# Two-layer modulated transformer trunk with three attention head groups and paired FFNs

A Trainium2 kernel in Tile, and a series of changes to it. Each change is traced through the code, then its result is given.

For each of two layers the kernel runs `ffn`, `mixer` and `ffn` on 256 tokens held in `h[0]` and `h[1]`, and ends with a final norm. Most weights stream from one DRAM array into `raw` tiles in the order of the code, are split into a rounded part and a remainder, and are multiplied by three matmuls into the four `A` and four `B` banks of PSUM. `mixer` forms three groups of heads: A with distance biases, B from a compressed key and value, and C with a mask that keeps the 64 best index scores. Modulation vectors for later blocks are accumulated by `Ada` jobs between the other work. All semaphores are generated from the reads and writes of tiles, and each tag of the pools `wk` and `ps` has a fixed number of slots that its tiles share.

## The inputs

The reference program's inputs, by name, type and shape:

~~~text
x: float32 [1, 256, 1024]
c: float32 [1, 1024]
positions: int32 [1, 256]
rel_bias: float32 [32, 11]
ada_w: float32 [2, 1024, 9216]
ada_b: float32 [2, 9216]
norm_ffn1: float32 [2, 1024]
ffn1_w_gu: float32 [2, 1024, 5632]
ffn1_w_down: float32 [2, 2816, 1024]
norm_mix: float32 [2, 1024]
w_in: float32 [2, 1024, 3112]
mla_q_norm: float32 [2, 256]
mla_w_uq: float32 [2, 256, 480]
mla_kv_norm: float32 [2, 128]
mla_w_ukv: float32 [2, 128, 640]
idx_k_norm: float32 [2, 64]
w_out: float32 [2, 1024, 1024]
norm_ffn2: float32 [2, 1024]
ffn2_w_gu: float32 [2, 1024, 5632]
ffn2_w_down: float32 [2, 2816, 1024]
final_norm: float32 [1024]
~~~

## The kernel

This version passes the check below.

~~~python
from contextlib import ExitStack
import numpy as np
import concourse.bass as bass
import concourse.tile as tile
from concourse import mybir
from concourse._compat import with_exitstack
from concourse.masks import make_identity
F32 = mybir.dt.float32
F32R = mybir.dt.float32r
I32 = mybir.dt.int32
AF = mybir.ActivationFunctionType
ALU = mybir.AluOpType
PSUM = bass.MemoryType.PSUM
DRAM = bass.MemoryType.DRAM
P = 128
DEPTH = 2
D = 1024
KD = D // P
T = 256
NT = T // P
DFF = 2816
NB = DFF // 256
HD = 64
AH, BH, CH = 6, 5, 5
EPS = 1e-6
HP = 400
NEG = -1e30
TOPK = T // 4
IDXH = 8
QA, KA, VA, CQ, CKV, KR, QC, KC, VC, IQ, IK, IW = (
    0, 384, 768, 1152, 1408, 1536, 1568, 1888, 2208, 2528, 3040, 3104)
IN_W = 3112
G1W = 488
SH1, SC1, G1, SH2, SC2, G2, SH3, SC3, G3 = range(9)
MOD_COLS = (SH1, SC1, SH2, SC2, SH3, SC3)
NCOLS = 8 + DEPTH * 24 + DEPTH * len(MOD_COLS) * KD
ROPE_INV = [1.0, 0.5623413324356079, 0.3162277638912201, 0.17782793939113617,
            0.10000000149011612, 0.05623413249850273, 0.03162277489900589, 0.017782794311642647,
            0.009999999776482582, 0.005623413249850273, 0.003162277629598975, 0.0017782794311642647,
            0.0010000000474974513, 0.000562341301701963, 0.0003162277571391314, 0.00017782794020604342]
BUCKET_FIRST = [0, 1, 2, 3, 4, 5, 6, 7, 8, 9, 10, 11, 12, 13, 14, 15,
                16, 19, 21, 24, 27, 31, 35, 40, 46, 52, 59, 67, 77, 87, 99, 113]
def ada_unit(l, v, i):
    return ("kc", "ada_w", l, (2 * i, 2 * i + 2), [(v * D, D)])
def gu_unit(name, l, b, side):
    if b == 0:
        return ("kc", name, l, (4 * side, 4 * side + 4), [(0, 256), (DFF, 256)])
    return ("ck", name, l, (0, KD), [(side * DFF + b * 256, 256)])
def dn_unit(name, l, b):
    return ("kc", name, l, (2 * b, 2 * b + 2), [(0, D)])
def win_unit(l, kind, ks, segs):
    return (kind, "w_in", l, ks, segs)
def wo_unit(l, c0, c1):
    return ("rows", "w_out", l, (c0, c1), [(0, D)])
def up_unit(l, part):
    return ("up", part, l, None, None)
def unit_len(u):
    kind, name, l, ks, segs = u
    if kind == "up":
        return 2 * 480 if name == "uq" else 640
    if kind == "rows":
        return 2 * D
    return (ks[1] - ks[0]) * sum(n for _, n in segs)
def unit_data(u, inp):
    kind, name, l, ks, segs = u
    if kind == "up" and name == "uq":
        return inp["mla_w_uq"][l].reshape(2, P, 480).transpose(1, 0, 2).reshape(P, -1)
    if kind == "up":
        return inp["mla_w_ukv"][l].reshape(P, BH, 2, HD).transpose(0, 2, 1, 3).reshape(P, -1)
    w = inp[name][l]
    if kind == "rows":
        return np.concatenate([w[c * P:(c + 1) * P] for c in ks], axis=1)
    w = w[ks[0] * P:ks[1] * P]
    w = np.concatenate([w[:, c:c + n] for c, n in segs], axis=1)
    nk = ks[1] - ks[0]
    if kind == "kc":
        return w.reshape(nk, P, -1).transpose(1, 0, 2).reshape(P, -1)
    return w.reshape(nk, P, -1, P).transpose(1, 2, 0, 3).reshape(P, -1)
def g1_units(l):
    segs = [(CQ, 384), (IK, 64), (KR, 32), (IW, 8)]
    return [win_unit(l, "kc", (0, 4), segs), win_unit(l, "kc", (4, 8), segs)]
def g2_units(l):
    return [win_unit(l, "kc", (0, 4), [(IQ, 512)]), win_unit(l, "kc", (4, 8), [(IQ, 512)])]
def c_units(l):
    return [win_unit(l, "ck", (0, 8), [(QC, 256)]), win_unit(l, "ck", (0, 8), [(QC + 256, 256)]),
            win_unit(l, "ck", (0, 8), [(QC + 512, 256)]), win_unit(l, "kc", (0, 8), [(VC + 128, 192)])]
def a_units(l):
    return [win_unit(l, "ck", (0, 8), [(QA + P * j, P), (KA + P * j, P)]) for j in range(3)]
def av_units(l):
    return [win_unit(l, "kc", (0, 4), [(VA, 384)]), win_unit(l, "kc", (4, 8), [(VA, 384)])]
WO_ORDER = [(0, 1), (2, 3), (4, 5), (6, 7)]
class Stream:
    def __init__(self):
        self.units = []
    def add(self, u):
        self.units.append(u)
def spread(n, parts, i):
    return n * (i + 1) // parts - n * i // parts
@with_exitstack
def trunk(ctx, tc, stream, x, cols, rows, positions, rel_bias, ada_b, final_norm, onehot, addc, inv, out, order):
    nc = tc.nc
    V, S, G, PE, SY = nc.vector, nc.scalar, nc.gpsimd, nc.tensor, nc.sync
    cst = ctx.enter_context(tc.tile_pool(name="cst", bufs=1))
    wk = ctx.enter_context(tc.tile_pool(name="wk", bufs=2))
    ps = ctx.enter_context(tc.tile_pool(name="ps", bufs=4, space=PSUM))
    dr = ctx.enter_context(tc.tile_pool(name="dr", bufs=1, space=DRAM))
    off = [0]
    cnt = [0]
    def nm(s):
        cnt[0] += 1
        return f"{s}_{cnt[0]}"
    def load(u, tag="raw"):
        n = unit_len(u)
        if tag == "raw":
            t = wk.tile([P, 2048], F32, tag="raw", name=nm("raw"), bufs=3)
        else:
            t = x4(nm("up"))
        SY.dma_start(t[:, :n], stream[off[0]:off[0] + P * n].rearrange("(p n) -> p n", p=P))
        off[0] += P * n
        order.append(u)
        return t
    def x4(name, dt=F32):
        return wk.tile([P, D], dt, tag="x4", name=name, bufs=9)
    def split(src, big=False):
        n = src.shape[1]
        if big:
            hi, lo = x4(nm("xhi"), F32R), x4(nm("xlo"), F32R)
        else:
            hi = wk.tile([P, 1024], F32R, tag="hi", name=nm("hi"), bufs=6)
            lo = wk.tile([P, 1024], F32R, tag="lo", name=nm("lo"), bufs=6)
        S.copy(hi[:, :n], src)
        V.tensor_sub(lo[:, :n], src, hi[:, :n].bitcast(F32))
        return hi, lo
    def split_unit(t, n, big=False):
        h = n // 2
        return [split(t[:, 0:h], big), split(t[:, h:n], big)]
    def psB():
        return ps.tile([P, 512], F32, tag="B", name=nm("pb"))
    def psA():
        return ps.tile([P, 512], F32, tag="A", name=nm("pa"))
    def mm3(o, a, b, asl, bsl, first, last):
        ah, al = a
        bh, bl = b
        PE.matmul(o, ah[asl], bh[bsl], start=first, stop=False)
        PE.matmul(o, ah[asl], bl[bsl], start=False, stop=False)
        PE.matmul(o, al[asl], bh[bsl], start=False, stop=last)
    h = []
    for t in range(NT):
        ht = cst.tile([P, D], F32, name=f"h{t}")
        h.append(ht)
    colt = cst.tile([P, NCOLS], F32, name="colt")
    SY.dma_start(colt, cols)
    pos_i = cst.tile([P, NT], I32, name="pos_i")
    SY.dma_start(pos_i, positions)
    invt = cst.tile([P, 16], F32, name="invt")
    SY.dma_start(invt, bass.AP(tensor=inv.tensor, offset=inv.offset, ap=[[0, P], [1, 16]]))
    ident = cst.tile([P, P], F32, name="ident")
    make_identity(nc, ident)
    identr = cst.tile([P, P], F32R, name="identr")
    V.tensor_copy(identr, ident)
    ones_f = wk.tile([P, T], F32, tag="sil", name="ones_f")[:, 0:P]
    V.memset(ones_f, 1.0)
    ones_c = cst.tile([P, 1], F32, name="ones_c")
    V.memset(ones_c, 1.0)
    ones_r = cst.tile([P, P], F32R, name="ones_r")
    V.tensor_copy(ones_r, ones_f)
    mhalf = cst.tile([P, 4], F32, name="mhalf")
    V.memset(mhalf, -0.5)
    invn = cst.tile([P, 3], F32, name="invn")
    for i, w in enumerate((256, 128, 64)):
        V.memset(invn[:, i:i + 1], 1.0 / w)
    cond = cst.tile([P, KD], F32, name="cond")
    S.activation(cond, colt[:, 0:8], AF.Silu)
    def rsqrt(dst, src):
        G.tensor_tensor(dst, src, mhalf[:, :src.shape[1]], op=ALU.pow)
    cosf = cst.tile([P, NT, 32], F32, name="cosf")
    sinf = cst.tile([P, NT, 32], F32, name="sinf")
    def rope_tables():
        pos = cst.tile([P, NT], F32, name="pos")
        V.tensor_copy(pos, pos_i)
        a = cst.tile([P, NT, 16], F32, name="rt_a")
        k = cst.tile([P, NT, 16], F32, name="rt_k")
        kh = cst.tile([P, NT, 16], F32, name="rt_kh")
        kl = cst.tile([P, NT, 16], F32, name="rt_kl")
        for t in range(NT):
            V.tensor_scalar(a[:, t], invt, pos[:, t:t + 1], None, op0=ALU.mult)
        magic = 1.5 * 2.0 ** 23
        two_pi = 2.0 * np.pi
        def bits(v, n):
            e = np.floor(np.log2(abs(v)))
            q = 2.0 ** (e - n + 1)
            return float(np.round(v / q) * q)
        c1 = bits(two_pi, 11)
        c2 = bits(two_pi - c1, 11)
        c3 = float(np.float32(two_pi - c1 - c2))
        V.tensor_scalar(k, a, 1.0 / two_pi, None, op0=ALU.mult)
        V.tensor_scalar(k, k, magic, None, op0=ALU.add)
        V.tensor_scalar(k, k, -magic, None, op0=ALU.add)
        V.tensor_scalar(kh, k, 1.0 / 4096.0, None, op0=ALU.mult)
        V.tensor_scalar(kh, kh, magic, None, op0=ALU.add)
        V.tensor_scalar(kh, kh, -magic, None, op0=ALU.add)
        V.tensor_scalar(kh, kh, 4096.0, None, op0=ALU.mult)
        V.tensor_sub(kl, k, kh)
        for m, c in ((kh, c1), (kl, c1), (kh, c2), (kl, c2), (k, c3)):
            V.scalar_tensor_tensor(a, m, -c, a, op0=ALU.mult, op1=ALU.add)
        lim = 3.1415925
        V.tensor_scalar(a, a, lim, -lim, op0=ALU.min, op1=ALU.max)
        V.tensor_scalar(k, a, -1.0, None, op0=ALU.mult)
        V.tensor_tensor(kl, a, k, op=ALU.max)
        V.tensor_scalar(kl, kl, -1.0, float(np.pi / 2), op0=ALU.mult, op1=ALU.add)
        S.activation(sinf[:, :, 16:32], a, AF.Sin)
        S.activation(cosf[:, :, 0:16], kl, AF.Sin)
        V.tensor_copy(cosf[:, :, 16:32], cosf[:, :, 0:16])
        V.tensor_scalar(sinf[:, :, 0:16], sinf[:, :, 16:32], -1.0, None, op0=ALU.mult)
    nbias = AH + CH + 1
    biasm = cst.tile([P, nbias, T], F32, name="biasm")
    def bias_tables():
        rb = cst.tile([32, nbias], F32, name="rb")
        V.memset(rb, 0.0)
        G.dma_start(rb[:, 0:AH + CH], rel_bias)
        oh = wk.tile([P, D], F32, tag="tok", name="oh")
        G.dma_start(oh[0:32, 0:512], onehot)
        G.dma_start(oh[32:32 + nbias, 512:1024], addc)
        p = psB()
        PE.matmul(p[0:nbias, :], rb, oh[0:32, 0:512], start=True, stop=True)
        g = wk.tile([P, D], F32, tag="tok", name="gtab")
        G.dma_start(g[0:nbias, 512:1024], addc)
        V.tensor_add(g[0:nbias, 0:512], p[0:nbias, :], g[0:nbias, 512:1024])
        scr = dr.tile([nbias, 512], F32, name="scr")
        G.dma_start(scr, g[0:nbias, 0:512])
        flip = wk.tile([P, T], F32, tag="sil", name="flip")[:, 0:P]
        G.memset(flip, 0.0)
        G.affine_select(out=flip, in_=flip, compare_op=ALU.not_equal, fill=1.0, base=-(P - 1),
                        pattern=[[1, P]], channel_multiplier=1)
        src = scr[:, :]
        for q in range(nbias // 4):
            s = wk.tile([P, D], F32, tag="tok", name=nm("brev"))
            G.dma_start(s.rearrange("p (h j) -> p h j", h=4),
                         bass.AP(tensor=src.tensor, offset=src.offset + q * 4 * 512, ap=[[1, P], [512, 4], [1, T]]))
            for j in range(2):
                p = psB()
                PE.matmul(p, flip, s[:, j * 512:(j + 1) * 512], start=True, stop=True)
                V.tensor_copy(biasm[:, 4 * q + 2 * j:4 * q + 2 * j + 2, :], p.rearrange("p (h j) -> p h j", h=2))
    class Ada:
        def __init__(self, l, v):
            self.l, self.v, self.i = l, v, 0
            self.acc = None
        def step(self):
            l, v, i = self.l, self.v, self.i
            gate = v in (G1, G2, G3)
            if i == 0:
                self.acc = x4(nm("acc"))
                if gate:
                    G.memset(self.acc, 0.0)
                    G.dma_start(self.acc[0:1, :], ada_b[l:l + 1, v * D:(v + 1) * D])
            raw = load(ada_unit(l, v, i))
            for kk in range(2):
                k = 2 * i + kk
                src = raw[:, kk * D:(kk + 1) * D]
                if k == 0 and not gate:
                    V.tensor_scalar(self.acc, src, cond[:, 0:1], None, op0=ALU.mult)
                else:
                    V.scalar_tensor_tensor(self.acc, src, cond[:, k:k + 1], self.acc, op0=ALU.mult, op1=ALU.add)
            self.i += 1
            if self.i == 4:
                self.finish()
        def finish(self):
            l, v, acc = self.l, self.v, self.acc
            if v in (G1, G2, G3):
                hi, lo = split(acc)
                g = wk.tile([P, D], F32, tag="gate", name=nm("gate"), bufs=1)
                for j in range(2):
                    p = psB()
                    js = slice(j * 512, (j + 1) * 512)
                    PE.matmul(p, ones_r, hi[:, js], start=True, stop=False)
                    PE.matmul(p, ones_r, lo[:, js], start=False, stop=True)
                    S.activation(g[:, js], p, AF.Copy, scale=(1.0 if v == G2 else 0.5))
                mods[l, v] = g
                return
            p = psB()
            for k in range(KD):
                PE.matmul(p[:, k:k + 1], acc[:, k * P:(k + 1) * P], ones_c, start=True, stop=True)
            m = wk.tile([P, KD], F32, tag="modc", name=nm("modc"), bufs=8)
            b = MOD_COLS.index(v)
            b0 = 8 + DEPTH * 24 + (l * len(MOD_COLS) + b) * KD
            V.tensor_add(m, p[:, 0:KD], colt[:, b0:b0 + KD])
            if v in (SC1, SC2, SC3):
                s = {SC1: 0, SC2: 1, SC3: 2}[v]
                gc = colt[:, 8 + 24 * l + 8 * s:16 + 24 * l + 8 * s]
                V.scalar_tensor_tensor(m, m, 1.0, gc, op0=ALU.add, op1=ALU.mult)
            mods[l, v] = m
    mods = {}
    class Jobs:
        def __init__(self, jobs, parts):
            self.q = [Ada(*j) for j in jobs]
            self.n = 4 * len(jobs)
            self.parts, self.i = parts, 0
        def run(self):
            for _ in range(spread(self.n, self.parts, self.i)):
                self.q[0].step()
                if self.q[0].i == 4:
                    self.q.pop(0)
            self.i += 1
    def rstd_of(t, z):
        ss = wk.tile([P, 4], F32, tag="ss", name=nm("ss"), bufs=4)
        for j in range(2):
            js = slice(j * 512, (j + 1) * 512)
            S.activation(z[:, js], h[t][:, js], AF.Square, scale=1.0 / 32.0, accum_out=ss[:, j:j + 1])
        V.scalar_tensor_tensor(ss[:, 2:3], ss[:, 0:1], EPS, ss[:, 1:2], op0=ALU.add, op1=ALU.add)
        rsqrt(ss[:, 3:4], ss[:, 2:3])
        return ss[:, 3:4]
    def norm_a(t, bank=None):
        z = wk.tile([P, D], F32, tag="tok", name=nm("z"))
        r = rstd_of(t, z)
        pp = []
        for j in range(2):
            js = slice(j * 512, (j + 1) * 512)
            if j == 0:
                V.tensor_scalar(z[:, js], h[t][:, js], r, None, op0=ALU.mult)
            else:
                S.activation(z[:, js], h[t][:, js], AF.Copy, scale=r)
            p = (bank or psB)()
            for c in range(4):
                PE.transpose(p[:, c * P:(c + 1) * P], z[:, j * 512 + c * P:j * 512 + (c + 1) * P], ident)
            pp.append(p)
        return z, pp
    def norm_b(t, nT, z, pp, a, sh):
        for j in range(2):
            for c in range(4):
                k = 4 * j + c
                o = z[:, k * P:(k + 1) * P]
                if j == 0:
                    V.tensor_scalar(o, pp[j][:, c * P:(c + 1) * P], a[:, k:k + 1], sh[:, k:k + 1],
                                    op0=ALU.mult, op1=ALU.add)
                else:
                    S.activation(o, pp[j][:, c * P:(c + 1) * P], AF.Identity, bias=sh[:, k:k + 1], scale=a[:, k:k + 1])
            zz = z[:, j * 512:(j + 1) * 512].rearrange("p (c t) -> p c t", c=4)
            hs = nT[0][:, 4 * j:4 * j + 4, t * P:(t + 1) * P]
            S.copy(hs, zz)
            V.tensor_sub(nT[1][:, 4 * j:4 * j + 4, t * P:(t + 1) * P], zz, hs.bitcast(F32))
    def norm(l, vsc, vsh, early=None):
        nT = [wk.tile([P, KD, T], F32R, tag=f"nT{i}", name=nm("nT"), bufs=1) for i in range(2)]
        def one(t):
            with tc.high_priority(offset=HP):
                z, pp = norm_a(t) if early is None else early[t]
                norm_b(t, nT, z, pp, mods[l, vsc], mods[l, vsh])
        return nT, [lambda t=t: one(t) for t in range(NT)]
    def residual(t, j, acc, g):
        z = wk.tile([P, T * 2], F32, tag="rz", name=nm("rz"))
        js = slice(j * 512, (j + 1) * 512)
        with tc.high_priority(offset=HP):
            V.tensor_tensor(z, acc[t][j], g[:, js], op=ALU.mult)
            V.tensor_add(h[t][:, js], h[t][:, js], z)
    def rowacc(acc, t, js_, a, w, first, last):
        ts_ = slice(t * P, (t + 1) * P)
        for x, y in ((0, 0), (0, 1), (1, 0)):
            for j in js_:
                PE.matmul(acc[t][j], a[x][:, ts_], w[y][:, j * 512:(j + 1) * 512],
                          start=first and x + y == 0, stop=last and x == 1)
    def chunk_tile():
        return (wk.tile([P, T], F32R, tag="chh", name=nm("chh"), bufs=6),
                wk.tile([P, T], F32R, tag="chl", name=nm("chl"), bufs=6))
    def ffn(l, wgu, wdn, nT, norm_fns, jobs, gate_v, first=False):
        acc = [[None, None], [None, None]]
        skew = 2
        gu_units_, dn_units_, act = {}, {}, {}
        def get_gu(b):
            if b not in gu_units_:
                gg = split_unit(load(gu_unit(wgu, l, b, 0)), 2048)
                uu = split_unit(load(gu_unit(wgu, l, b, 1)), 2048)
                gu_units_[b] = (gg, uu)
            return gu_units_[b]
        def gu_mm(p, f):
            gg, uu = get_gu(f // 2)
            for w, o in ((gg[f % 2], 0), (uu[f % 2], 256)):
                for k in range(KD):
                    mm3(p[:, o:o + T], w, (nT[0][:, k], nT[1][:, k]), (slice(None), slice(k * P, (k + 1) * P)),
                        slice(None), k == 0, k == KD - 1)
        def gu_rows(t):
            p = psB()
            ws = [w for side in get_gu(0) for w in side]
            for k in range(KD):
                a = [n[:, k, t * P:(t + 1) * P] for n in nT]
                cs = slice((k % 2) * 512, (k % 2 + 1) * 512)
                mm3(p, a, ws[k // 2], slice(None), (slice(None), cs), k == 0, k == KD - 1)
            sil = wk.tile([P, T], F32, tag="sil", name=nm("sil"))
            S.activation(sil, p[:, 0:256], AF.Silu)
            pr = wk.tile([P, T], F32, tag="pr", name=nm("pr"))
            V.tensor_tensor(pr, sil, p[:, 256:512], op=ALU.mult)
            return pr
        def gu_act(p, f):
            sil = wk.tile([P, T], F32, tag="sil", name=nm("sil"))
            S.activation(sil, p[:, 0:256], AF.Silu)
            pr = wk.tile([P, T], F32, tag="pr", name=nm("pr"))
            V.tensor_tensor(pr, sil, p[:, 256:512], op=ALU.mult)
            ch = chunk_tile()
            S.copy(ch[0], pr)
            V.tensor_sub(ch[1], pr, ch[0].bitcast(F32))
            act[f] = ch
        def down(f, t, js_):
            rowacc(acc, t, js_, act[f], dn_units_[f // 2][f % 2], f == 0, f == 2 * NB - 1)
        for t in range(NT):
            norm_fns[t]()
        pr = [gu_rows(t) for t in range(NT)]
        for f in range(2):
            p = psB()
            for t in range(NT):
                PE.transpose(p[:, t * P:(t + 1) * P], pr[t][:, f * P:(f + 1) * P], ident)
            act[f] = chunk_tile()
            S.copy(act[f][0], p[:, 0:T])
            V.tensor_sub(act[f][1], p[:, 0:T], act[f][0].bitcast(F32))
        for b in range(NB):
            get_gu(b)
            for f in (2 * b, 2 * b + 1):
                if b:
                    p = psB()
                    gu_mm(p, f)
                    with tc.high_priority(offset=HP):
                        gu_act(p, f)
            dn_units_[b] = split_unit(load(dn_unit(wdn, l, b)), 2048, b >= NB - skew)
            jobs.run()
            if b == 6 and first:
                bias_tables()
                rope_tables()
            if b == 1:
                for t in range(NT):
                    for j in range(2):
                        acc[t][j] = psA()
            for bd in ([NB - skew - 1] if b == NB - 1 else [b - 1] if 1 <= b < NB - skew else []):
                for f in (2 * bd, 2 * bd + 1):
                    for t in range(NT):
                        down(f, t, range(2))
        for t in range(NT):
            for j in range(2):
                for f in range(2 * (NB - skew), 2 * NB):
                    down(f, t, [j])
                residual(t, j, acc, mods[l, gate_v])
    def rope_inplace(xv, t, g, eng=None):
        E = eng or V
        if eng is None:
            ta = wk.tile([P, T], F32, tag="sil", name=nm("ta"))
            tb = wk.tile([P, T], F32, tag="pr", name=nm("tb"))
        else:
            ta = wk.tile([P, 384], F32, tag="pe", name=nm("tab"))
            tb = ta[:, 192:384]
        t1 = ta[:, 0:32 * g].rearrange("p (g d) -> p g d", g=g)
        t2 = tb[:, 0:32 * g].rearrange("p (g d) -> p g d", g=g)
        E.tensor_tensor(t1, xv, cosf[:, t, None, :].to_broadcast([P, g, 32]), op=ALU.mult)
        E.tensor_tensor(t2[:, :, 0:16], xv[:, :, 16:32], sinf[:, t, None, 0:16].to_broadcast([P, g, 16]), op=ALU.mult)
        E.tensor_tensor(t2[:, :, 16:32], xv[:, :, 0:16], sinf[:, t, None, 16:32].to_broadcast([P, g, 16]), op=ALU.mult)
        E.tensor_tensor(xv, t1, t2, op=ALU.add)
    def mixer(l, nT, norm_fns, jobs):
        sl = slice(None)
        gains = wk.tile([P, 448], F32, tag="gains", name=nm("gains"), bufs=1)
        SY.dma_start(gains, bass.AP(tensor=rows.tensor, offset=rows.offset + l * 448, ap=[[0, P], [1, 448]]))
        def tok_proj(p, t, ws, w0, width):
            k = 0
            nk = sum(n for _, n in ws)
            for w, n in ws:
                for i in range(n):
                    a = (nT[0][:, k, t * P:(t + 1) * P], nT[1][:, k, t * P:(t + 1) * P])
                    wv = w0(i)
                    PE.matmul(p, a[0], w[0][:, wv], start=(k == 0), stop=False)
                    PE.matmul(p, a[0], w[1][:, wv], start=False, stop=False)
                    PE.matmul(p, a[1], w[0][:, wv], start=False, stop=(k == nk - 1))
                    k += 1
        def kc_split(units):
            ws = []
            for u in units:
                n = unit_len(u)
                nk = u[3][1] - u[3][0]
                for w in split_unit(load(u), n):
                    ws.append((w, nk // 2))
            return ws, n // nk
        def tok_full(t, units_ws, width):
            p = psA()
            tok_proj(p[:, 0:width], t, units_ws, lambda i: slice(i * width, (i + 1) * width), width)
            return p
        norm_fns[0]()
        w1, wd1 = kc_split(g1_units(l))
        kn, iw = [], []
        ikr, cqk = [], []
        norm_fns[1]()
        for t in range(NT):
            p = tok_full(t, w1, wd1)
            st = wk.tile([P, 12], F32, tag="st", name=nm("st"), bufs=2)
            cc = wk.tile([P, 488], F32, tag="cc", name=nm("cc"), bufs=2)
            for i, (a, b) in enumerate(((0, 256), (256, 384), (384, 448))):
                S.activation(cc[:, a:b], p[:, a:b], AF.Square, accum_out=st[:, i:i + 1])
            V.tensor_tensor(st[:, 3:6], st[:, 0:3], invn, op=ALU.mult)
            V.tensor_scalar(st[:, 6:9], st[:, 3:6], EPS, None, op0=ALU.add)
            rsqrt(st[:, 9:12], st[:, 6:9])
            for i, (a, b) in enumerate(((0, 256), (256, 384), (384, 448))):
                V.scalar_tensor_tensor(cc[:, a:b], p[:, a:b], st[:, 9 + i:10 + i], gains[:, a:b],
                                       op0=ALU.mult, op1=ALU.mult)
            S.copy(cc[:, 448:480], p[:, 448:480])
            S.activation(cc[:, 480:488], p[:, 480:488], AF.Copy, scale=float(IDXH ** -0.5 * HD ** -0.5))
            rope_inplace(bass.AP(tensor=cc.tensor, offset=cc[:, 384:385].offset, ap=[cc[:, 384:385].ap[0], [64, 2], [1, 32]]), t, 2)
            cqk.append(cc)
            rep = wk.tile([P, T], F32, tag="sil", name=nm("rep"))[:, 0:P].rearrange("p (a b) -> p a b", a=2)
            V.tensor_copy(rep, cc[:, None, 384:448].to_broadcast([P, 2, HD]))
            ikr.append(rep)
        w2, wd2 = kc_split(g2_units(l))
        tok = []
        for t in range(NT):
            tk = wk.tile([P, D], F32, tag="tok", name=nm("iqq"))
            p = tok_full(t, w2, wd2)
            S.copy(tk[:, 0:512], p)
            rope_inplace(tk[:, 0:512].rearrange("p (g d) -> p g d", g=8)[:, :, 0:32], t, 8)
            tok.append(tk)
        uq = load(up_unit(l, "uq"), "acc")
        ukv = load(up_unit(l, "ukv"), "acc")
        c4 = x4(nm("cT"))
        cT = c4[:, 0:768].rearrange("p (c t) -> p c t", c=3)
        ikT = c4[:, 768:1024]
        for t in range(NT):
            ts_ = slice(t * P, (t + 1) * P)
            p = psB()
            for i in range(3):
                PE.transpose(p[:, i * P:(i + 1) * P], cqk[t][:, i * P:(i + 1) * P], ident)
            PE.transpose(p[:, 384:512], ikr[t].rearrange("p a b -> p (a b)"), ident)
            S.copy(cT[:, :, ts_], p[:, 0:384].rearrange("p (c t) -> p c t", c=3))
            V.tensor_copy(ikT[:, ts_], p[:, 384:512])
        iqT = x4(nm("iqT")).rearrange("p (c t) -> p c t", c=4)
        for t in range(NT):
            p = psB()
            for i in range(4):
                PE.transpose(p[:, i * P:(i + 1) * P], tok[t][:, i * P:(i + 1) * P], ident)
            S.copy(iqT[:, :, t * P:(t + 1) * P], p.rearrange("p (c t) -> p c t", c=4))
        causal = biasm[:, nbias - 1, :]
        work = wk.tile([P, 384], F32, tag="work", name=nm("work"), bufs=1)
        msk = wk.tile([P, 384], F32R, tag="msk", name=nm("msk"), bufs=1)
        def index_scores():
            for hh in range(IDXH):
                hs = slice((hh % 2) * 64, (hh % 2) * 64 + 64)
                p = psB()
                PE.matmul(p[:, 0:128], iqT[hs, hh // 2, 0:128], ikT[hs, 0:128], start=True, stop=True)
                PE.matmul(p[:, 128:384], iqT[hs, hh // 2, 128:256], ikT[hs, 0:256], start=True, stop=True)
                rel = wk.tile([P, 384], F32, tag="neg", name=nm("rel"), bufs=2)
                S.activation(rel, p[:, 0:384], AF.Relu)
                for t, (a, b) in enumerate(((0, 128), (128, 384))):
                    other = causal[:, 128:256] if t == 0 else causal
                    V.scalar_tensor_tensor(work[:, a:b], rel[:, a:b], cqk[t][:, 480 + hh:481 + hh],
                                           other if hh == 0 else work[:, a:b], op0=ALU.mult, op1=ALU.add)
            m8 = wk.tile([P, 2, 8], F32, tag="m8", name=nm("m8"), bufs=1)
            for r in range(TOPK // 8):
                for t, (a, b) in enumerate(((0, 128), (128, 384))):
                    V.max(m8[:, t], work[:, a:b])
                    V.match_replace(work[:, a:b], m8[:, t], work[:, a:b], -3.4e38)
            V.tensor_scalar(msk, work, -3.2e38, -(2.0 ** 100), op0=ALU.is_gt, op1=ALU.mult)
        kt2 = x4(nm("ktok"))
        ktok, vB = [], x4(nm("vB"))[:, 0:768].rearrange("p (t c) -> p t c", t=NT)
        for t in range(NT):
            ts_ = slice(t * P, (t + 1) * P)
            p = psA()
            for i in range(2):
                PE.matmul(p[:, 0:480], cT[:, i, ts_], uq[:, i * 480:(i + 1) * 480], start=(i == 0), stop=(i == 1))
            S.activation(tok[t][:, 512:992], p[:, 0:480], AF.Copy, scale=float(96 ** -0.5))
            rope_inplace(tok[t][:, 512:992].rearrange("p (g d) -> p g d", g=BH)[:, :, 64:96], t, BH, G)
            kt = kt2[:, t * 480:(t + 1) * 480]
            ktv = kt.rearrange("p (g d) -> p g d", g=BH)
            p = psA()
            PE.matmul(p[:, 0:320], cT[:, 2, ts_], ukv[:, 0:320], start=True, stop=True)
            S.copy(ktv[:, :, 0:64], p[:, 0:320].rearrange("p (g d) -> p g d", g=BH))
            p = psA()
            PE.matmul(p[:, 0:320], cT[:, 2, ts_], ukv[:, 320:640], start=True, stop=True)
            S.copy(vB[:, t, 0:320], p[:, 0:320])
            G.tensor_copy(ktv[:, :, 64:96], cqk[t][:, None, 448:480].to_broadcast([P, BH, 32]))
            ktok.append(kt)
        def wchunk(p, w, c0):
            for k in range(KD):
                mm3(p[:, c0:c0 + 256], w, (nT[0][:, k], nT[1][:, k]), (sl, slice(k * P, (k + 1) * P)), sl,
                    k == 0, k == KD - 1)
        def qk_tiles():
            return [c for n in ("q", "k") for x in [x4(nm(n))] for c in (x[:, 0:256], x[:, 256:512], x[:, 512:768])]
        cu = c_units(l)
        cw = []
        qkC = qk_tiles()
        def c_chunk(i):
            if i % 2 == 0:
                cw.extend(split_unit(load(cu[i // 2]), 2048))
            p = psA()
            wchunk(p, cw[i], 0)
            if i < 2:
                S.activation(qkC[i], p[:, 0:256], AF.Copy, scale=0.125)
                return
            for half in range(2):
                src = p[half * 64:half * 64 + 64, 0:256]
                s = 2 * i + half
                if s < CH:
                    S.activation(qkC[s // 2][(s % 2) * 64:(s % 2) * 64 + 64, :], src, AF.Copy, scale=0.125)
                else:
                    j = s - CH
                    S.copy(qkC[3 + j // 2][(j % 2) * 64:(j % 2) * 64 + 64, :], src)
        def c_values():
            cv = [(w, 4) for w in split_unit(load(cu[3]), 8 * 192)]
            for t in range(NT):
                p = psA()
                tok_proj(p[:, 0:128], t, [(cw[5], 8)], lambda i: slice(i * 128, (i + 1) * 128), 128)
                tok_proj(p[:, 128:320], t, cv, lambda i: slice(i * 192, (i + 1) * 192), 192)
                S.copy(vC[:, t, 0:320], p[:, 0:320])
        otok = []
        def head(qT, kT, v, hv, bias, use_mask, hout, ptbank=psB):
            p = psB()
            PE.matmul(p[:, 0:128], qT[:, 0:128], kT[:, 0:128], start=True, stop=not use_mask)
            if use_mask:
                PE.matmul(p[:, 0:128], identr, msk[:, 0:128], start=False, stop=True)
            PE.matmul(p[:, 128:384], qT[:, 128:256], kT[:, 0:256], start=True, stop=not use_mask)
            if use_mask:
                PE.matmul(p[:, 128:384], identr, msk[:, 128:384], start=False, stop=True)
            neg = wk.tile([P, 384], F32, tag="neg", name=nm("neg"), bufs=2)
            sm = wk.tile([P, 6], F32, tag="sm", name=nm("sm"), bufs=4)
            for t, (a, b) in enumerate(((0, 128), (128, 384))):
                V.tensor_tensor_reduce(out=neg[:, a:b], in0=p[:, a:b], in1=bias[:, 128:256] if t == 0 else bias,
                                       op0=ALU.add, op1=ALU.min, scale=-1.0, scalar=3.0e38, accum_out=sm[:, t:t + 1])
            pe = wk.tile([P, 384], F32, tag="pe", name=nm("pe"), bufs=2)
            for t, (a, b) in enumerate(((0, 128), (128, 384))):
                S.activation(pe[:, a:b], neg[:, a:b], AF.Exp, bias=sm[:, t:t + 1], scale=-1.0,
                             accum_out=sm[:, 2 + t:3 + t])
            V.reciprocal(sm[:, 4:6], sm[:, 2:4])
            pt = ptbank()
            for i in range(3):
                PE.transpose(pt[:, i * P:(i + 1) * P], pe[:, i * P:(i + 1) * P], ident)
            pT = wk.tile([P, 384], F32, tag="pT", name=nm("pT"), bufs=2)
            S.copy(pT, pt[:, 0:384])
            hv = slice(hv * HD, (hv + 1) * HD)
            PE.matmul(p[:, 384:448], pT[:, 0:128], v[:, 0, hv], start=True, stop=True)
            PE.matmul(p[:, 448:512], pT[:, 128:256], v[:, 0, hv], start=True, stop=False)
            PE.matmul(p[:, 448:512], pT[:, 256:384], v[:, 1, hv], start=False, stop=True)
            if not otok:
                for t in range(NT):
                    otok.append(wk.tile([P, D], F32, tag="tok", name=nm("otok")))
            for t in range(NT):
                V.tensor_scalar(otok[t][:, hout * HD:(hout + 1) * HD], p[:, 384 + t * HD:448 + t * HD],
                                sm[:, 4 + t:5 + t], None, op0=ALU.mult)
        qkB = {}
        def qk_headB(hh):
            p = psB()
            for t in range(NT):
                PE.transpose(p[0:96, t * P:(t + 1) * P], tok[t][:, 512 + hh * 96:512 + (hh + 1) * 96], ident)
                PE.transpose(p[0:96, 256 + t * P:256 + (t + 1) * P], ktok[t][:, hh * 96:(hh + 1) * 96], ident)
            qk = wk.tile([96, 512], F32, tag="qkB", name=nm("qkB"), bufs=5)
            S.copy(qk, p[0:96, :])
            qkB[hh] = qk
        au = a_units(l)
        qkA = qk_tiles()
        def a_chunk(j):
            w = split_unit(load(au[j]), 2048)
            p = psA()
            wchunk(p, w[0], 0)
            wchunk(p, w[1], 256)
            S.activation(qkA[j], p[:, 0:256], AF.Copy, scale=0.125)
            S.copy(qkA[3 + j], p[:, 256:512])
        def headB(i):
            head(qkB[i][:, 0:256], qkB[i][:, 256:512], vB, i, causal, False, AH + i, psA)
        def headC(i):
            hs = slice((i % 2) * 64, (i % 2) * 64 + 64)
            head(qkC[i // 2][hs, :], qkC[3 + i // 2][hs, :], vC, i, biasm[:, AH + i, :], True, AH + BH + i)
        def headA(i):
            hs = slice((i % 2) * 64, (i % 2) * 64 + 64)
            head(qkA[i // 2][hs, :], qkA[3 + i // 2][hs, :], vA, i, biasm[:, i, :], False, i, psA)
        acc = [[None, None], [None, None]]
        seq = [c for pr in WO_ORDER for c in pr]
        oT, wo = {}, {}
        def prep(ci):
            c = seq[ci]
            if ci % 2 == 0:
                u = wo_unit(l, *WO_ORDER[ci // 2])
                wo[ci], wo[ci + 1] = split_unit(load(u), 2048, ci == 6)
            p = psB()
            for t in range(NT):
                PE.transpose(p[:, t * P:(t + 1) * P], otok[t][:, c * P:(c + 1) * P], ident)
            chn = chunk_tile()
            S.copy(chn[0], p[:, 0:256])
            V.tensor_sub(chn[1], p[:, 0:256], chn[0].bitcast(F32))
            oT[ci] = chn
        def wout(ci, t, js_):
            rowacc(acc, t, js_, oT[ci], wo[ci], ci == 0, ci == 7)
        for i in range(BH):
            qk_headB(i)
        a_chunk(0)
        for i in range(BH):
            headB(i)
            if i == 1:
                a_chunk(1)
            if i == 3:
                a_chunk(2)
        index_scores()
        av, wda = kc_split(av_units(l))
        vA = x4(nm("vA"))[:, 0:768].rearrange("p (t c) -> p t c", t=NT)
        for t in range(NT):
            p = tok_full(t, av, wda)
            S.copy(vA[:, t, :], p[:, 0:384])
        for i in range(AH):
            headA(i)
            if i < 5:
                c_chunk(i)
            if i < 2:
                jobs.run()
        vC = x4(nm("vC"))[:, 0:768].rearrange("p (t c) -> p t c", t=NT)
        c_values()
        for t in range(NT):
            for j in range(2):
                acc[t][j] = psA()
        for ci in range(CH):
            headC(ci)
            prep(ci)
            for t in range(NT):
                wout(ci, t, range(2))
        for ci in range(5, 8):
            prep(ci)
        for t in range(NT):
            for j in range(2):
                for ci in (5, 6, 7):
                    wout(ci, t, [j])
                residual(t, j, acc, mods[l, G2])
    start = Jobs([(0, SC1), (0, SH1)], 2)
    start.run()
    for t in range(NT):
        SY.dma_start(h[t], x[t * P:(t + 1) * P, :])
    early = [norm_a(t, psA) for t in range(NT)]
    start.run()
    plan = {(0, 1): [(0, G1), (0, SC2), (0, SH2), (0, SC3)], (0, 2): [(0, SH3), (0, G2)],
            (0, 3): [(0, G3), (1, SC1), (1, SH1), (1, SC2), (1, SH2)],
            (1, 1): [(1, G1), (1, SC3), (1, SH3)], (1, 2): [(1, G2)], (1, 3): [(1, G3)]}
    for l in range(DEPTH):
        nT, fns = norm(l, SC1, SH1, early)
        early = None
        ffn(l, "ffn1_w_gu", "ffn1_w_down", nT, fns, Jobs(plan[l, 1], NB), G1, l == 0)
        nT, fns = norm(l, SC2, SH2)
        mixer(l, nT, fns, Jobs(plan[l, 2], 2))
        nT, fns = norm(l, SC3, SH3)
        ffn(l, "ffn2_w_gu", "ffn2_w_down", nT, fns, Jobs(plan[l, 3], NB), G3)
    fn = x4("fn")
    SY.dma_start(fn, bass.AP(tensor=final_norm.tensor, offset=final_norm.offset, ap=[[0, P], [1, D]]))
    for t in range(NT):
        z = wk.tile([P, D], F32, tag="tok", name=nm("fz"))
        r = rstd_of(t, z)
        for j in range(2):
            js = slice(j * 512, (j + 1) * 512)
            V.scalar_tensor_tensor(z[:, js], h[t][:, js], r, fn[:, js], op0=ALU.mult, op1=ALU.mult)
            SY.dma_start(out[t * P:(t + 1) * P, js], z[:, js])
def shape_tables():
    i = np.arange(512)
    d = 255 - i
    bucket = np.searchsorted(np.asarray(BUCKET_FIRST), np.maximum(d, 0), side="right") - 1
    onehot = ((bucket[None, :] == np.arange(32)[:, None]) & (d >= 0)[None, :]).astype(np.float32)
    cnt = (d >= 0) * ((d <= 128).astype(int) + (d % 4 == 0) + (d % 16 == 0))
    la = np.where(cnt > 0, np.log(np.maximum(cnt, 1)), NEG).astype(np.float32)
    lc = np.where(d >= 0, 0.0, NEG).astype(np.float32)
    return onehot, np.stack([la] * AH + [lc] * (CH + 1))
def build(order, arrays, out_shape):
    import concourse.bacc as bacc
    nc = bacc.Bacc("TRN2", target_bir_lowering=False, num_devices=1)
    aps = {n: nc.dram_tensor(f"in_{n}_dram", s, mybir.dt.from_np(np.dtype(t)), kind="ExternalInput").ap()
           for n, (s, t) in arrays.items()}
    o = nc.dram_tensor("out_0_dram", out_shape, F32, kind="ExternalOutput").ap()
    with tile.TileContext(nc, schedule_with_timeline_sim=True) as tc:
        trunk(tc, aps["stream"], aps["x"], aps["cols"], aps["rows"], aps["positions"], aps["rel_bias"],
              aps["ada_b"], aps["final_norm"], aps["onehot"], aps["addc"], aps["inv"], o, order)
    return nc
_STREAM_LEN = DEPTH * (D * 9 * D + 2 * (D * 2 * DFF + DFF * D) + D * IN_W + D * D + 256 * 480 + 128 * 640)
def kernel(**inputs):
    from concourse.bass_utils import run_bass_kernel_spmd
    inp = {n: np.asarray(a) for n, a in inputs.items()}
    onehot, addc = shape_tables()
    cols = np.concatenate(
        [inp["c"].reshape(KD, P).T]
        + [inp[n][l].reshape(KD, P).T for l in range(DEPTH) for n in ("norm_ffn1", "norm_mix", "norm_ffn2")]
        + [inp["ada_b"][l, v * D:(v + 1) * D].reshape(KD, P).T for l in range(DEPTH) for v in MOD_COLS], axis=1)
    rows = np.concatenate([inp["mla_q_norm"], inp["mla_kv_norm"], inp["idx_k_norm"]], axis=1)
    arrays = {
        "x": inp["x"].reshape(T, D), "cols": cols, "rows": rows,
        "positions": inp["positions"].reshape(NT, P).T, "rel_bias": inp["rel_bias"], "ada_b": inp["ada_b"],
        "final_norm": inp["final_norm"], "onehot": onehot, "addc": addc,
        "inv": np.asarray(ROPE_INV, np.float32),
    }
    specs = {n: (a.shape, a.dtype) for n, a in arrays.items()}
    specs["stream"] = ((_STREAM_LEN,), np.float32)
    order = []
    nc = build(order, specs, (T, D))
    stream = np.empty(_STREAM_LEN, np.float32)
    o = 0
    for u in order:
        d = unit_data(u, inp)
        stream[o:o + d.size] = d.ravel()
        o += d.size
    assert o == _STREAM_LEN
    arrays["stream"] = stream
    feeds = {f"in_{n}_dram": np.ascontiguousarray(a) for n, a in arrays.items()}
    r = run_bass_kernel_spmd(nc, [feeds], core_ids=[0])
    return r.results[0]["out_0_dram"].reshape(1, T, D)
~~~

## The check

Each version is built for the chip and then run in the instruction-level simulator with its race detector on. The run must end, and the outputs must be finite and agree with the reference within bounds. A version can fail by a data race (a PSUM bank conflict among them), a semaphore race, a deadlock, NaN or inf, wrong values, a read of memory that it has not written, or a refusal by the build. The simulator fills memory that was never written with NaN and refuses most reads of bytes that still belong to an earlier tile. Tile gives a tile its slot at its first write; tiles of one tag take their slots in the order in which the code first writes them, while other ready work may be reordered; a deadlock over slots is found when the kernel is built.

## Change 1, to the kernel above

~~~diff
--- before.py
+++ after.py
@@ -242,14 +242,17 @@
                 PE.matmul(p, flip, s[:, j * 512:(j + 1) * 512], start=True, stop=True)
                 V.tensor_copy(biasm[:, 4 * q + 2 * j:4 * q + 2 * j + 2, :], p.rearrange("p (h j) -> p h j", h=2))
     class Ada:
-        def __init__(self, l, v):
-            self.l, self.v, self.i = l, v, 0
+        def __init__(self, l, v, big=False):
+            self.l, self.v, self.i, self.big = l, v, 0, big
             self.acc = None
         def step(self):
             l, v, i = self.l, self.v, self.i
             gate = v in (G1, G2, G3)
             if i == 0:
-                self.acc = x4(nm("acc"))
+                if self.big:
+                    self.acc = x4(nm("acc"))
+                else:
+                    self.acc = wk.tile([P, D], F32, tag="acc", name=nm("acc"), bufs=1)
                 if gate:
                     G.memset(self.acc, 0.0)
                     G.dma_start(self.acc[0:1, :], ada_b[l:l + 1, v * D:(v + 1) * D])
@@ -714,7 +717,7 @@
                 for ci in (5, 6, 7):
                     wout(ci, t, [j])
                 residual(t, j, acc, mods[l, G2])
-    start = Jobs([(0, SC1), (0, SH1)], 2)
+    start = Jobs([(0, SC1, True), (0, SH1, True)], 2)
     start.run()
     for t in range(NT):
         SY.dma_start(h[t], x[t * P:(t + 1) * P, :])
~~~

The change gives the accumulators of `Ada`, other than those of the two opening jobs, a one-slot tag `acc`, and leaves `x4` at nine slots. Two things are to be checked: whether each `acc` tile is read for the last time by `finish` without waiting on the next job's first write, and whether the pools `cst` and `wk` with the added 4 KiB slot fit the SBUF of a partition.

A job first writes `self.acc` in `step` at `i == 0`, by `G.memset(self.acc, 0.0)` for a gate and by `V.tensor_scalar(self.acc, src, cond[:, 0:1], None, op0=ALU.mult)` otherwise. Its last readers are in `finish`: `split(acc)`, or the eight matmuls with `ones_c`. `run` starts the next job only after that `finish`, so the reads that free the slot always come first, and one slot closes no circle.

In KiB per partition, `wk` reserves 24 for `raw`, 9 × 4 = 36 for `x4`, 48 for `hi` and `lo`, 16 for `nT0` and `nT1`, 12 for `chh` and `chl`, 10 for `qkB`, 8 for `tok`, 9 for `neg`, `pe` and `pT`, 12 for `gate`, `rz`, `sil` and `pr`, 3.81 for `cc`, 3 for `work` and `msk`, 1.75 for `gains` and 0.69 for the small tags.

That is 184.25, and `acc` makes it 188.25. `cst` takes 8 for `h`, 12 for `biasm` and 3.4 for the rest. The Trainium skill, "SBUF — State Buffer", gives about 208 usable, so about 184.6 remain and `wk` cannot be placed.

Verdict: the build refuses it.

Result: the version was refused by the build.

~~~text
ValueError: Not enough space for pool "wk" with 188.25 kb per partition, max_allocated=0 in MemoryType.SB. There was 184.4375 kb per partition left
  Pool allocated at kernel.py:104
  line 784, in kernel: nc = build(order, specs, (T, D))
  line 762, in build: trunk(tc, aps["stream"], aps["x"], aps["cols"], aps["rows"], aps["positions"], aps["rel_bias"],
~~~

## Change 2, to the kernel above

~~~diff
--- before.py
+++ after.py
@@ -435,14 +435,10 @@
                 for f in range(2 * (NB - skew), 2 * NB):
                     down(f, t, [j])
                 residual(t, j, acc, mods[l, gate_v])
-    def rope_inplace(xv, t, g, eng=None):
+    def rope_inplace(xv, t, g, eng=None, tags=("sil", "pr")):
         E = eng or V
-        if eng is None:
-            ta = wk.tile([P, T], F32, tag="sil", name=nm("ta"))
-            tb = wk.tile([P, T], F32, tag="pr", name=nm("tb"))
-        else:
-            ta = wk.tile([P, 384], F32, tag="pe", name=nm("tab"))
-            tb = ta[:, 192:384]
+        ta = wk.tile([P, T], F32, tag=tags[0], name=nm("ta"))
+        tb = wk.tile([P, T], F32, tag=tags[1], name=nm("tb"))
         t1 = ta[:, 0:32 * g].rearrange("p (g d) -> p g d", g=g)
         t2 = tb[:, 0:32 * g].rearrange("p (g d) -> p g d", g=g)
         E.tensor_tensor(t1, xv, cosf[:, t, None, :].to_broadcast([P, g, 32]), op=ALU.mult)
@@ -548,7 +544,6 @@
                     V.max(m8[:, t], work[:, a:b])
                     V.match_replace(work[:, a:b], m8[:, t], work[:, a:b], -3.4e38)
             V.tensor_scalar(msk, work, -3.2e38, -(2.0 ** 100), op0=ALU.is_gt, op1=ALU.mult)
-        kt2 = x4(nm("ktok"))
         ktok, vB = [], x4(nm("vB"))[:, 0:768].rearrange("p (t c) -> p t c", t=NT)
         for t in range(NT):
             ts_ = slice(t * P, (t + 1) * P)
@@ -556,8 +551,8 @@
             for i in range(2):
                 PE.matmul(p[:, 0:480], cT[:, i, ts_], uq[:, i * 480:(i + 1) * 480], start=(i == 0), stop=(i == 1))
             S.activation(tok[t][:, 512:992], p[:, 0:480], AF.Copy, scale=float(96 ** -0.5))
-            rope_inplace(tok[t][:, 512:992].rearrange("p (g d) -> p g d", g=BH)[:, :, 64:96], t, BH, G)
-            kt = kt2[:, t * 480:(t + 1) * 480]
+            rope_inplace(tok[t][:, 512:992].rearrange("p (g d) -> p g d", g=BH)[:, :, 64:96], t, BH, G, ("pra", "prb"))
+            kt = wk.tile([P, 480], F32, tag="ktok", name=nm("ktok"), bufs=2)
             ktv = kt.rearrange("p (g d) -> p g d", g=BH)
             p = psA()
             PE.matmul(p[:, 0:320], cT[:, 2, ts_], ukv[:, 0:320], start=True, stop=True)
@@ -676,10 +671,9 @@
             oT[ci] = chn
         def wout(ci, t, js_):
             rowacc(acc, t, js_, oT[ci], wo[ci], ci == 0, ci == 7)
+        a_chunk(0)
         for i in range(BH):
             qk_headB(i)
-        a_chunk(0)
-        for i in range(BH):
             headB(i)
             if i == 1:
                 a_chunk(1)
~~~

The change gives the rope on `G` scratch tags `pra` and `prb`, moves `ktok` from `x4` to its own tag, and interleaves each `qk_headB(i)` with `headB(i)`. Two things are to be checked: whether the added slots fit the SBUF of a partition beside the unchanged `x4` and `qkB`, and whether the first write of `otok` can get a `tok` slot while later `qk_headB` calls still read `tok`.

`pra` and `prb` hold [P, 256] F32 tiles with the pool's two slots each: 2 × 2 × 1 = 4 KiB. `ktok` holds 480 × 4 bytes in two slots, 3.75 KiB. `x4` keeps `bufs=9`, `qkB` keeps `bufs=5`, and `pe` stays for `head`, so nothing shrinks. The tags of `wk` already add up to 184.25 KiB, among them `hi` and `lo` 48, `x4` 36, `raw` 24, `nT0` and `nT1` 16, `qkB` 10. The new total is 192. The Trainium skill, "SBUF — State Buffer", gives about 208 KiB usable, and `cst` takes 23.4 of it, 20 in `h` and `biasm`, which leaves about 184.6.

The interleaved loop holds a second fault. `otok` needs a `tok` slot, both slots belong to `tok[0]` and `tok[1]` until `qk_headB(4)`, and heads 0 to 3 keep the four `B` banks that this call needs one of.

Space is claimed for the whole pool, while slots are scheduled on leaving `with tile.TileContext(nc, ...)`. The build therefore stops at the pool `wk`.

Verdict: the build refuses it.

Result: the version was refused by the build.

~~~text
ValueError: Not enough space for pool "wk" with 192 kb per partition, max_allocated=0 in MemoryType.SB. There was 184.4375 kb per partition left
  Pool allocated at kernel.py:104
  line 775, in kernel: nc = build(order, specs, (T, D))
  line 753, in build: trunk(tc, aps["stream"], aps["x"], aps["cols"], aps["rows"], aps["positions"], aps["rel_bias"],
~~~

## Change 3, to the kernel above

~~~diff
--- before.py
+++ after.py
@@ -435,14 +435,10 @@
                 for f in range(2 * (NB - skew), 2 * NB):
                     down(f, t, [j])
                 residual(t, j, acc, mods[l, gate_v])
-    def rope_inplace(xv, t, g, eng=None):
+    def rope_inplace(xv, t, g, eng=None, tags=("sil", "pr")):
         E = eng or V
-        if eng is None:
-            ta = wk.tile([P, T], F32, tag="sil", name=nm("ta"))
-            tb = wk.tile([P, T], F32, tag="pr", name=nm("tb"))
-        else:
-            ta = wk.tile([P, 384], F32, tag="pe", name=nm("tab"))
-            tb = ta[:, 192:384]
+        ta = wk.tile([P, T], F32, tag=tags[0], name=nm("ta"))
+        tb = wk.tile([P, T], F32, tag=tags[1], name=nm("tb"))
         t1 = ta[:, 0:32 * g].rearrange("p (g d) -> p g d", g=g)
         t2 = tb[:, 0:32 * g].rearrange("p (g d) -> p g d", g=g)
         E.tensor_tensor(t1, xv, cosf[:, t, None, :].to_broadcast([P, g, 32]), op=ALU.mult)
@@ -639,7 +635,7 @@
             for t in range(NT):
                 PE.transpose(p[0:96, t * P:(t + 1) * P], tok[t][:, 512 + hh * 96:512 + (hh + 1) * 96], ident)
                 PE.transpose(p[0:96, 256 + t * P:256 + (t + 1) * P], ktok[t][:, hh * 96:(hh + 1) * 96], ident)
-            qk = wk.tile([96, 512], F32, tag="qkB", name=nm("qkB"), bufs=5)
+            qk = wk.tile([96, 512], F32, tag="qkB", name=nm("qkB"), bufs=3)
             S.copy(qk, p[0:96, :])
             qkB[hh] = qk
         au = a_units(l)
~~~

The change takes the scratch of the rope on `G` from `sil` and `pr` instead of `pe`, and cuts `qkB` from five slots to three. Two things are to be checked: whether the fourth and fifth `qk_headB` can get `qkB` slots from heads that follow them in the code without a cycle through `psB` and `otok`, and whether `sil` and `pr` slots come free for that rope.

All five `qk_headB` calls stand before `headB(0)`. The first three fill the three `qkB` slots and return their `B` banks. The fourth and fifth run their transposes into two of the four banks, and their `S.copy(qk, p[0:96, :])` waits. Those transposes are the last reads of `tok`, so `otok` can get both slots. `headB(0)` takes a third bank, and its score matmuls are the only readers of `qkB[0]`, which frees a slot for the fourth copy and returns a bank. `headB(1)` does the same for the fifth. No head waits for the copy of a later `qk_headB`.

In `sil`, the two `rep` tiles hold both slots until `ikr[t]` is transposed. Besides the filled `rep`, those transposes need `ident` and a `psB()` bank, so they run while the ropes after `w2` wait. Those ropes then take `sil` and `pr` and release them at their final add on `V`. The rope on `G` comes next in both tags and uses 32 × 5 = 160 of 256 columns, so it gets its slots.

Verdict: it passes the check.

Result: the version passed the check.

## Change 4, to the kernel above

~~~diff
--- before.py
+++ after.py
@@ -548,7 +548,6 @@
                     V.max(m8[:, t], work[:, a:b])
                     V.match_replace(work[:, a:b], m8[:, t], work[:, a:b], -3.4e38)
             V.tensor_scalar(msk, work, -3.2e38, -(2.0 ** 100), op0=ALU.is_gt, op1=ALU.mult)
-        kt2 = x4(nm("ktok"))
         ktok, vB = [], x4(nm("vB"))[:, 0:768].rearrange("p (t c) -> p t c", t=NT)
         for t in range(NT):
             ts_ = slice(t * P, (t + 1) * P)
@@ -557,7 +556,7 @@
                 PE.matmul(p[:, 0:480], cT[:, i, ts_], uq[:, i * 480:(i + 1) * 480], start=(i == 0), stop=(i == 1))
             S.activation(tok[t][:, 512:992], p[:, 0:480], AF.Copy, scale=float(96 ** -0.5))
             rope_inplace(tok[t][:, 512:992].rearrange("p (g d) -> p g d", g=BH)[:, :, 64:96], t, BH, G)
-            kt = kt2[:, t * 480:(t + 1) * 480]
+            kt = wk.tile([P, 480], F32, tag="ktok", name=nm("ktok"), bufs=2)
             ktv = kt.rearrange("p (g d) -> p g d", g=BH)
             p = psA()
             PE.matmul(p[:, 0:320], cT[:, 2, ts_], ukv[:, 0:320], start=True, stop=True)
@@ -639,7 +638,7 @@
             for t in range(NT):
                 PE.transpose(p[0:96, t * P:(t + 1) * P], tok[t][:, 512 + hh * 96:512 + (hh + 1) * 96], ident)
                 PE.transpose(p[0:96, 256 + t * P:256 + (t + 1) * P], ktok[t][:, hh * 96:(hh + 1) * 96], ident)
-            qk = wk.tile([96, 512], F32, tag="qkB", name=nm("qkB"), bufs=5)
+            qk = wk.tile([96, 512], F32, tag="qkB", name=nm("qkB"), bufs=3)
             S.copy(qk, p[0:96, :])
             qkB[hh] = qk
         au = a_units(l)
~~~

The change moves the two `ktok` halves of one `x4` tile to a two-slot tag of their own and cuts `qkB` from five slots to three. Two things are to be checked: whether the new `ktok` slots fit the SBUF of a partition once two `qkB` slots are gone, and whether the last two `qk_headB` calls and the early `headB` calls can progress without a cycle through `qkB`, `psB` and `tok`.

A `ktok` tile is 480 × 4 = 1,920 bytes, so two slots take 3.75 KiB. `qkB` tiles are 512 × 4 bytes, and going from five to three frees 4 KiB. `x4` keeps nine slots. The tags of `wk` added up to 184.25 KiB and now make 184.0. The Trainium skill, "SBUF — State Buffer", gives about 208 KiB usable; `cst` takes 23.4, with 20 in `h` and `biasm`, and about 184.6 remain. The pool fits.

The loop over `qk_headB` still stands whole before `headB(0)`. Calls 0 to 2 fill `qkB` and give back their `B` banks. Calls 3 and 4 transpose into two of the four banks and wait in `S.copy(qk, p[0:96, :])` for a `qkB` slot. With their transposes done, `tok` and `ktok` have no reader left, so both `tok` slots are open to `otok`.

`headB(0)` takes a third bank. Its score matmuls finish with `qkB[0]`, the copy of call 3 proceeds and its bank returns. `headB(1)` frees `qkB[1]` for call 4 in the same way. Every wait ends at work that can already run.

Verdict: it passes the check.

Result: the version passed the check.
